# A change to a kernel

A Trainium2 kernel in raw Bass. Each change is traced through the code before it is run; then its result is given, and at the end why.

## The inputs

From the reference program:

~~~python
D_MODEL = 1024
BATCH = 1
SEQ = 256
DEPTH = 1
DEC_BATCH = 8
DEC_SEQ = 4
PAST_LEN = 256
PAGE_SIZE = 128
HEAD_DIM = 64
MIX_WIDTH = D_MODEL
SB_WIDTH = MIX_WIDTH // 2
NSA_WIDTH = MIX_WIDTH - SB_WIDTH
H_SB = SB_WIDTH // HEAD_DIM
H_NSA = NSA_WIDTH // HEAD_DIM
KV_GROUPS = 2
HPG = H_NSA // KV_GROUPS
COMP_BLOCK = 32
COMP_STRIDE = 16
COMP_HID = 128
SEL_BLOCK = 64
TOP_N = 8
WINDOW = 512
Q_BLOCK = 128
PEER_HEADS = 8
N_KEYS = 128
N_EXPERTS = N_KEYS * N_KEYS
PEER_TOPK = 16
D_KEY = 256
TOK_CHUNK = 256
ALPHA = (2.0 * DEPTH) ** 0.25
BETA = (8.0 * DEPTH) ** -0.25
LN_EPS = 1e-5
NEG = -1e30
FORCE = 1e4
SCALE = HEAD_DIM ** -0.5
OFF_SBKV = SB_WIDTH
OFF_QB = 3 * SB_WIDTH
OFF_NSAKV = OFF_QB + NSA_WIDTH
OFF_WIN = OFF_NSAKV + 4 * KV_GROUPS * HEAD_DIM
OFF_GATE = OFF_WIN + 2 * KV_GROUPS * HEAD_DIM
IN_COLS = OFF_GATE + 3 * H_NSA
kernel_name = 'hybrid_stickbreak_nsa_peer_step'
_drawn_inputs = setup_inputs
def setup_inputs(seed: int = 0) -> dict:
    key = jax.random.key(seed)
    ks = jax.random.split(key, 20)
    nrm = lambda k, shape, scale: jax.random.normal(k, shape, jnp.float32) * scale
    n_pages = PAST_LEN // PAGE_SIZE
    n_used = DEC_BATCH * n_pages
    n_pool = n_used + max(1, n_used // 4)
    win_buf = min(WINDOW, PAST_LEN)
    page_table = jax.random.permutation(ks[0], n_pool)[:n_used].reshape(DEC_BATCH, n_pages).astype(jnp.int32)
    return {
        'x_prompt': nrm(ks[1], (BATCH, SEQ, D_MODEL), 1.0),
        'x_sample': nrm(ks[2], (DEC_BATCH, DEC_SEQ, D_MODEL), 1.0),
        'cache_sb_kv': nrm(ks[3], (DEPTH, n_pool, PAGE_SIZE, 2, H_SB, HEAD_DIM), 1.0),
        'cache_nsa_kv': nrm(ks[4], (DEPTH, n_pool, PAGE_SIZE, 4, KV_GROUPS, HEAD_DIM), 1.0),
        'cache_win_kv': nrm(ks[5], (DEPTH, DEC_BATCH, win_buf, 2, KV_GROUPS, HEAD_DIM), 1.0),
        'page_table': page_table,
        'w_in': nrm(ks[6], (DEPTH, D_MODEL, IN_COLS), D_MODEL ** -0.5),
        'cmp_pe': nrm(ks[7], (DEPTH, 2, COMP_BLOCK, HEAD_DIM), 0.1),
        'cmp_w1': nrm(ks[8], (DEPTH, 2, COMP_BLOCK, HEAD_DIM, COMP_HID), (COMP_BLOCK * HEAD_DIM) ** -0.5),
        'cmp_w2': nrm(ks[9], (DEPTH, 2, COMP_HID, HEAD_DIM), COMP_HID ** -0.5),
        'mix_norm_g': 1.0 + nrm(ks[10], (DEPTH, MIX_WIDTH), 0.02),
        'w_out': nrm(ks[11], (DEPTH, MIX_WIDTH, D_MODEL), BETA * MIX_WIDTH ** -0.5),
        'ln1_g': 1.0 + nrm(ks[12], (DEPTH, D_MODEL), 0.02),
        'ln1_b': nrm(ks[13], (DEPTH, D_MODEL), 0.02),
        'peer_w_q': nrm(ks[14], (DEPTH, D_MODEL, PEER_HEADS * D_KEY), D_MODEL ** -0.5),
        'peer_sub_keys': nrm(ks[15], (DEPTH, PEER_HEADS, 2, N_KEYS, D_KEY // 2), (D_KEY // 2) ** -0.5),
        'peer_u': nrm(ks[16], (DEPTH, N_EXPERTS, D_MODEL), D_MODEL ** -0.5),
        'peer_v': nrm(ks[17], (DEPTH, N_EXPERTS, D_MODEL), BETA),
        'ln2_g': 1.0 + nrm(ks[18], (DEPTH, D_MODEL), 0.02),
        'ln2_b': nrm(ks[19], (DEPTH, D_MODEL), 0.02),
    }
def setup_inputs(seed=0):
    import zlib
    import numpy as np
    out = dict(_drawn_inputs(seed))
    spreads = {}
    factors = {}
    for name, (base, spread) in spreads.items():
        noise = np.random.default_rng([zlib.crc32(name.encode()), seed]).standard_normal(out[name].shape)
        drawn = base * np.exp(spread * noise) if base else spread * noise
        out[name] = __import__('jax').numpy.asarray(drawn.astype(out[name].dtype))
    for name, factor in factors.items():
        out[name] = (out[name] * factor).astype(out[name].dtype)
    return out
~~~

## The kernel

This version passes the check below. Parts that the changes do not touch are left out, as marked.

~~~python
from contextlib import ExitStack
import numpy as np
import concourse.bass as bass
from concourse import mybir
F32 = mybir.dt.float32
F32R = mybir.dt.float32r
I32 = mybir.dt.int32
U32 = mybir.dt.uint32
ALU = mybir.AluOpType
ACT = mybir.ActivationFunctionType
AX = mybir.AxisListType.X
D = 1024
KD = D // 128
TP = 256
NB = 8
TS = 4
T = TP + NB * TS
TOK = [(0, 128), (128, 128), (256, 32)]
PAST = 256
PAGES = NB * 2
HD = 64
# ... lines 22 to 25 left out
NC_ = 15
NSEQ = 1 + NB
ZT = 23
KA, VA, QB, CK, SK, SV, WK, WV, GT = 4, 8, 12, 16, 18, 19, 20, 21, 22
NE = 128
# ... lines 31 to 50 left out
    bias = np.zeros((128, 8, 2, NC_))
    mask = np.zeros((128, 2, NC_))
    for tt in range(2):
# ... lines 54 to 61 left out
    tab = np.zeros((128, 2, PAST + 32))
# ... lines 63 to 86 left out
    order, at, parts = {}, 0, []
# ... lines 88 to 95 left out
NLIVE = sum(CONST[n][1] for n in ("ident", "ones", "iota", "rowoff", "rowlen"))
def trunk(nc, xT, w_in, w_gate, w_out, w_q, keysT, uT, v, w1, pe_cmp, w2, vecs, cache_sb, cache_nsa,
# ... lines 98 to 100 left out
    with ctx:
# ... lines 102 to 104 left out
        def at(name, shape, where, dt=F32):
            return nc.alloc_sbuf_tensor_at(name, [shape[0]] + list(shape[1:]), dt, offset=base + 4 * where)
# ... lines 107 to 116 left out
        vec = at("vec", [128, 5, KD], bump(5 * KD))
# ... lines 118 to 122 left out
        at_w1 = bump(4096)
# ... lines 124 to 126 left out
        xTs = at("xTs", [128, KD, T], at_x)
# ... lines 128 to 141 stand in the diff
        ckT = at("ckT", [128, NSEQ, NC_], o)
# ... lines 143 to 147 left out
        qbd_a = at("qbd_a", [128, 4, NB, 8], o)
        o += 256
        qbd_b = at("qbd_b", [128, NB, 32], o)
# ... lines 151 to 155 left out
        grow = at("grow", [128, 2, 3], o)
        gtmp = at("gtmp", [128, 2, 24], o + 16)
# ... lines 158 to 163 left out
        gnat = at("gnat", [128, 3, 24], rest + 176)
        zb = at("zb", [128, 768], at_cmp)
        lb = at("lb", [128, 768], at_cmp + 768)
        sp_ = at("sp_", [128, 768], at_cmp + 1536)
# ... lines 168 to 185 stand in the diff
        h_hi = at("h_hi", [128, KD, T], at_h, F32R)
        h_lo = at("h_lo", [128, KD, T], at_con + NLIVE, F32R)
# ... lines 188 to 192 left out
        sT = at("sT", [128, 3, 16, 128], at_a + 2048)
# ... lines 194 to 220 left out
        yT = at("yT", [128, KD, T], at_a)
        a_dram = nc.dram_tensor("activations", [NE, 128, T], F32, kind="Internal").ap()
        ps = ctx.enter_context(nc.psum_tensor("ps", [128, 8, 512], F32))
        def k(name, rows=128):
            a, n = CONST[name]
            return con[0:rows, a:a + n]
        def sem(name):
            return ctx.enter_context(nc.semaphore(name))
        con_in, x_in, small_in, pt_in, page_in, win_in, keys_in = map(
            sem, ("con_in", "x_in", "small_in", "pt_in", "page_in", "win_in", "keys_in"))
        full = [sem(f"ring_full{r}") for r in range(4)]
        z_mm, z_sb, v_mm, v_sb, gate_sb, q_ready, cmp_ready, zero_done = map(sem, (
            "z_mm", "z_sb", "v_mm", "v_sb", "gate_sb", "q_ready", "cmp_ready", "zero_done"))
        cb_mm, ch_mm, ch_sb, ckv_mm, ckv_sb = map(sem, ("cb_mm", "ch_mm", "ch_sb", "ckv_mm", "ckv_sb"))
        sb_qk, sb_zc, sb_ln, sb_sp, sb_tri, sb_arg, sb_w, sb_pv, sb_o = map(sem, (
            "sb_qk", "sb_zc", "sb_ln", "sb_sp", "sb_tri", "sb_arg", "sb_w", "sb_pv", "sb_o"))
        ss_qk, ss_ln, ss_sp, ss_tri, ss_arg, ss_w, ss_pv, ss_o = map(sem, (
            "ss_qk", "ss_ln", "ss_sp", "ss_tri", "ss_arg", "ss_w", "ss_pv", "ss_o"))
        nc_qk, nc_s, nc_e, nc_p, nc_t, nc_pt = map(sem, ("nc_qk", "nc_s", "nc_e", "nc_p", "nc_t", "nc_pt"))
        np_qk, np_s, np_e, np_p, np_t, np_pt, np_pv, np_o = map(sem, (
            "np_qk", "np_s", "np_e", "np_p", "np_t", "np_pt", "np_pv", "np_o"))
        ns_qk, ns_z, ns_t, ns_s, ns_e, ns_p, ns_tb, ns_pt, ns_pv, ns_o = map(sem, (
# ... lines 243 to 249 stand in the diff
        u_act, one_ready, g_mm, g_sb = map(sem, ("u_act", "one_ready", "g_mm", "g_sb"))
        spill = [sem(f"spill{r}") for r in range(2)]
        a_full = [sem(f"a_full{r}") for r in range(4)]
        y_mul, y_h, y_l = map(sem, ("y_mul", "y_h", "y_l"))
        dve_link, act_link = map(sem, ("dve_link", "act_link"))
        out_y, out_kv, out_win = map(sem, ("out_y", "out_kv", "out_win"))
        N_IN, N_OUT, N_Q = GT, KD, 16
# ... lines 257 to 261 left out
        M_U, M_V = N_Q, N_Q + NE
        U_ALONE = NE - T // 8
# ... lines 264 to 269 left out
        def _(sp):
# ... lines 271 to 303 left out
            sp.wait_ge(g_mm, 2 + T // 2)
            for r in range(4):
                sp.dma_start(a_in[:, r, :], a_dram[r]).then_inc(a_full[r], 16)
            with sp.Fori(1, NE // 4) as i:
                for r in range(4):
                    sp.wait_ge(part_lo, 8 * i + 2 * (M_V + r - 3))
# ... lines 310 to 318 stand in the diff
        def _(pool):
# ... lines 320 to 328 left out
            for b in range(NB):
                for p in range(2):
# ... lines 331 to 336 left out
                    pool.dma_start(nsk[:, n, :], src(cache_nsa).rearrange("a p c -> (a p) c")).then_inc(page_in, 16)
            pool.dma_start(win_out[:, 0:PAST - TS, :], win_rows[:, TS:PAST, :]).then_inc(out_win, 16)
            pool.wait_ge(z_sb, 4 + ZT)
            pool.dma_start(kv_out[:, 0:8, :], zT[:, KA:KA + 8, :]).then_inc(out_kv, 16)
            pool.dma_start(kv_out[:, 8:14, :], zT[:, CK:CK + 6, :]).then_inc(out_kv, 16)
# ... lines 342 to 350 stand in the diff
            mm = nc.tensor.matmul
            ident = k("ident")
# ... lines 353 to 417 left out
            def sb_scores(h):
                if h >= 2:
                    pe.wait_ge(sb_zc, h - 1)
                hp, half = h // 2, slice((h % 2) * HD, (h % 2 + 1) * HD)
# ... lines 422 to 435 left out
            def sb_values(h):
                pe.wait_ge(sb_w, h + 1)
                hp, x = h // 2, (h % 2) * 384
                if h % 2 == 0 and hp >= 2:
                    pe.wait_ge(sb_o, hp - 1)
                half = slice((h % 2) * HD, (h % 2 + 1) * HD)
# ... lines 442 to 447 left out
            sb_sums(0)
# ... lines 449 to 468 stand in the diff
            mm(ps[:, 3, 0:256], k("negones"), sp_[:, 256:512], start=False, stop=False)
            mm(ps[:, 3, 0:256], k("negones", 32), sp_[0:32, 512:768], start=False, stop=False)
# ... lines 471 to 509 stand in the diff
                    ins = mm(ps[:, b, 128:384], zT[half, QB + r, 128:256], zT[half, kt, 0:256],
                             start=True, stop=True)
                ins.then_inc(np_qk, 1)
            def np_turn(n):
# ... lines 514 to 519 stand in the diff
                                                  pb[:, n % 2, br, c * 128:(c + 1) * 128], ident)
                ins.then_inc(np_t, 1)
            def np_values(n):
# ... lines 523 to 573 stand in the diff
                        nc.tensor.transpose(ps[:, 2 + br, p * 256 + w * 128:p * 256 + (w + 1) * 128],
                                            spb[:, br, w, p * 128:(p + 1) * 128], ident)
                    nc.tensor.transpose(ps[0:32, 0, br * 256 + w * 128:br * 256 + (w + 1) * 128],
                                        spb[:, br, w, 256:288], ident)
# ... lines 578 to 583 stand in the diff
                c = slice(b * 32, (b + 1) * 32)
# ... lines 585 to 603 left out
            def norm_sums(n, x):
                for c in range(KD):
# ... lines 606 to 613 stand in the diff
            def parts(slot, x_hi, x_lo, c, bank, start, stop):
# ... lines 615 to 619 left out
            def project_parts(slot, bank, lows, between=lambda kd: None):
                for kd in range(KD):
                    if kd % 4 == 0:
                        pe.wait_ge(part_lo, lows[kd // 4])
                    ins = parts(slot, h_hi[:, kd, :], h_lo[:, kd, :], kd, bank, kd == 0, kd == KD - 1)
                    if kd % 4 == 3:
                        ins.then_inc(w_mm, 1)
                    between(kd)
            def halves(i, m):
                return 8 * i + (2 * m + 1), 8 * i + (2 * m + 2)
# ... lines 630 to 636 left out
            for tt, (t0, n) in enumerate(TOK):
                if tt:
                    pe.wait_ge(s_sb, tt)
                for c in range(16):
# ... lines 641 to 652 stand in the diff
                for tt, (t0, n) in enumerate(TOK):
# ... lines 654 to 692 left out
        def _(act):
            A = nc.scalar.activation
            done = [0]
            def link(ins):
                done[0] += 1
                ins.then_inc(act_link, 1)
                act.wait_ge(act_link, done[0])
# ... lines 700 to 742 left out
            def sb_exp(h):
# ... lines 744 to 747 left out
                A(wb[:, x], ab[:, x], ACT.Exp).then_inc(sb_w, 1)
            sb_soft(0)
            for h in range(8):
                if h + 1 < 8:
                    sb_soft(h + 1)
# ... lines 753 to 759 stand in the diff
                link(A(lb[rows, c], ps[rows, b, 0:w], ACT.Abs))
            for rows, c, b in parts:
                link(A(lb[rows, c], lb[rows, c], ACT.Exp, scale=-1.0))
# ... lines 763 to 779 stand in the diff
                x = (n % 2) * 16
                for br in range(2):
                    for tt, c in enumerate((slice(0, 128), slice(128, 384))):
                        y = x + 2 * br + tt
                        ins = A(pb[:, n % 2, br, c], pb[:, n % 2, br, c], ACT.Exp, bias=sm[:, y:y + 1],
                                accum_out=sm[:, y + 4:y + 5])
                ins.then_inc(np_e, 1)
            np_exp(0)
# ... lines 788 to 830 stand in the diff
                    act.wait_ge(w_mm, used)
                x = slice(0, D) if half is None else slice(half * D // 2, (half + 1) * D // 2)
                nc.scalar.copy(w_hi[slot][:, x], ring[:, ring_slot, x]).then_inc(part_hi, 2 if half is None else 1)
# ... lines 834 to 836 left out
            for m in range(N_Q):
# ... lines 838 to 847 stand in the diff
                act.wait_ge(w_mm, 8 * i + 2 * (M_U + first + r + 1))
                if first + r >= 2:
                    act.wait_ge(spill[r % 2], 32 * i + 16 * ((first + r) // 2))
                A(u_out[:, r % 2, :], ps[:, r, 0:T], ACT.Gelu_apprx_tanh).then_inc(u_act, 1)
            def high_then_gelu(i, r, first=0):
# ... lines 853 to 860 stand in the diff
            act.wait_ge(rt_exp_in, 3)
            for tt, (t0, n) in enumerate(TOK):
                A(pick[0:n, tt, 2, :], pick[0:n, tt, 2, :], ACT.Exp).then_inc(rt_exp, 1)
# ... lines 864 to 897 left out
                highs_down(0, j)
# ... lines 899 to 905 stand in the diff
            done = [0]
            def link(ins):
                done[0] += 1
                ins.then_inc(dve_link, 1)
                dve.wait_ge(dve_link, done[0])
# ... lines 911 to 920 left out
            for g in range(2):
                half = slice(g * HD, (g + 1) * HD)
# ... lines 923 to 957 left out
            dve.wait_ge(ss_ln, 1)
            dve.wait_ge(sb_tri, 8)
            V.scalar_tensor_tensor(sp_[:, 0:512], zb[:, 0:512], 0.0, lb[:, 0:512], ALU.max, ALU.add)
# ... lines 961 to 986 stand in the diff
            link(V.tensor_tensor(v4, v4, cm, ALU.mult))
# ... lines 988 to 990 left out
            gate = gnat[:, 0:2, :].rearrange("p w (h b) -> p h w b", b=3)
# ... lines 992 to 997 stand in the diff
                dve.wait_ge(np_qk, n + 1)
# ... lines 999 to 1009 left out
            def np_scale(n):
# ... lines 1011 to 1018 left out
                for br in range(2):
                    for tt, c in enumerate((slice(0, 128), slice(128, 384))):
                        y = x + 8 + 2 * br + tt
                        ins = V.tensor_scalar(pb[:, n % 2, br, c], pb[:, n % 2, br, c], sm[:, y:y + 1], None, ALU.mult)
# ... lines 1023 to 1062 stand in the diff
                ins = V.tensor_copy(oT[half, 4:8, TP:T].rearrange("p r (b t) -> p b r t", t=TS),
                                    ps[half, 4, 0:256].rearrange("p (b g r t) -> p b g r t", g=2, r=4, t=TS)[:, :, g, :, :])
# ... lines 1065 to 1068 left out
            V.tensor_scalar(rrow[:, :], ps[:, 1, 0:T], 1.0 / 512, EPS, ALU.mult, ALU.add).then_inc(rm_sd, 1)
            dve.wait_ge(rm_sd, 2)
            V.reciprocal(srow[:, :], srow[:, :])
            link(V.reciprocal(rrow[:, :], rrow[:, :]))
# ... lines 1073 to 1099 stand in the diff
                V.tensor_tensor(w_lo[slot][:, x], ring[:, ring_slot, x], w_hi[slot][:, x].bitcast(F32),
                                ALU.subtract).then_inc(part_lo, 2 if half is None else 1)
# ... lines 1102 to 1218 left out
                lows_down(0, NE - 4 + r, r < 3)
# ... lines 1220 to 1230 stand in the diff
    np_ = lambda a: np.asarray(a)
# ... lines 1232 to 1293 left out
~~~

## The check

Each version is built for the chip and then run in the instruction-level simulator with its race detector on. The run must end, and the outputs must be finite and agree with the reference within bounds. A version can fail by a data race, a semaphore race, a deadlock, NaN or inf, wrong values, a read of memory that it has not written, or a refusal by the build. The simulator fills memory that was never written with NaN and refuses most reads of bytes that still belong to an earlier tile.

## Change 1, to the kernel above

~~~diff
--- before.py
+++ after.py
@@ -128,14 +128,17 @@
         vnat = at("vnat", [128, 3, 6, 128], at_h)
         o = at_a
         kvs = at("kvs", [128, PAGES, 1024], o)
-        winkv = at("winkv", [128, NB, 512], o)
         o += PAGES * 1024
         nsk = at("nsk", [128, PAGES, 256], o)
         o += PAGES * 256
         at_cmp = o
+        winkv = at("winkv", [128, NB, 512], at_cmp + 4096)
+        zss = at("zss", [128, 2, 512], at_cmp + 8192)
+        ptss = at("ptss", [128, 2, 512], at_cmp + 8192)
         cmpT = at("cmpT", [128, 2 * NSEQ, 2, 128], o)
         o += 2 * 2 * NSEQ * 128
         zT = at("zT", [128, ZT, T], o)
+        spb = at("spb", [128, 2, 2, PAST + 32], o + VA * T)
         o += ZT * T
         oT = at("oT", [128, KD, T], o)
         o += KD * T
@@ -168,18 +171,15 @@
         ab = at("ab", [128, 768], at_cmp + 2304)
         wb = at("wb", [128, 768], at_cmp + 3072)
         ptc = at("ptc", [NC_, 8, TP], at_cmp)
-        sc_ = at("sc_", [128, 16, NC_], at_cmp + 2048)
-        ptcs = at("ptcs", [NC_, 256], at_cmp + 2304)
-        zcs = at("zcs", [NC_, 256], at_cmp + 2560)
-        ssc = at("ssc", [128, 2, NC_], at_cmp + 2816)
-        sm = at("sm", [128, 160], at_cmp + 2880)
-        zns = at("zns", [32, 2, 256], at_cmp + 3072)
-        ptns = at("ptns", [32, 2, 256], at_cmp + 3584)
+        sc_ = at("sc_", [128, 16, NC_], at_cmp + 3840)
+        zns = at("zns", [32, 2, 256], at_w1 + 3072)
+        ptns = at("ptns", [32, 2, 256], at_w1 + 3072)
+        zcs = at("zcs", [NC_, 256], at_w1 + 3584)
+        ptcs = at("ptcs", [NC_, 256], at_w1 + 3584)
+        ssc = at("ssc", [128, 2, NC_], at_w1 + 3840)
+        sm = at("sm", [128, 160], at_w1 + 3872)
         pb = at("pb", [128, 2, 2, 384], at_w1)
         ptb = at("ptb", [128, 2, 2, 384], at_w1 + 1536)
-        spb = at("spb", [128, 2, 2, PAST + 32], at_w1)
-        zss = at("zss", [128, 2, 512], at_w1 + 1152)
-        ptss = at("ptss", [128, 2, 512], at_w1 + 2176)
         sqb = at("sqb", [128, KD, T], at_w1)
         srow = at("srow", [128, T], at_w1 + 2304)
         rrow = at("rrow", [128, T], at_w1 + 2592)
@@ -243,7 +243,8 @@
             "ns_qk", "ns_z", "ns_t", "ns_s", "ns_e", "ns_p", "ns_tb", "ns_pt", "ns_pv", "ns_o"))
         rm_sq, rm_mm, rm_sd, rm_on = map(sem, ("rm_sq", "rm_mm", "rm_sd", "rm_on"))
         m_mm, m_pre = map(sem, ("m_mm", "m_pre"))
-        ln_mm, ln_c, ln_sq, ln_v, ln_sd, ln_h = map(sem, ("ln_mm", "ln_c", "ln_sq", "ln_v", "ln_sd", "ln_h"))
+        ln_mm, ln_c, ln_sq, ln_v, ln_sd, ln_g, ln_h = map(sem, (
+            "ln_mm", "ln_c", "ln_sq", "ln_v", "ln_sd", "ln_g", "ln_h"))
         h_h, h_l, q_sb, s_mm, s_sb = map(sem, ("h_h", "h_l", "q_sb", "s_mm", "s_sb"))
         part_hi, part_lo, w_mm = map(sem, ("part_hi", "part_lo", "w_mm"))
         rt_exp_in, rt_exp, rt_pick, rt_t, rt_slot = map(sem, ("rt_exp_in", "rt_exp", "rt_pick", "rt_t", "rt_slot"))
@@ -310,9 +311,10 @@
                     sp.dma_start(ring[:, (AT_V + r) % 4, :], tile(v, i, r)).then_inc(full[(AT_V + r) % 4], 16)
                     sp.wait_ge(y_l, 4 * i + r - 3)
                     sp.dma_start(a_in[:, r, :], tile(a_dram, i, r)).then_inc(a_full[r], 16)
-            sp.wait_ge(ln_h, 2 * KD)
-            sp.dma_start(y_out, yT[:, :, :]).then_inc(out_y, 16)
-            sp.wait_ge(out_y, 16)
+            for c in range(0, KD, 2):
+                sp.wait_ge(ln_h, c + 2)
+                sp.dma_start(y_out[:, c:c + 2, :], sqb[:, c:c + 2, :]).then_inc(out_y, 16)
+            sp.wait_ge(out_y, 16 * KD // 2)
             sp.wait_ge(out_kv, 32)
             sp.wait_ge(out_win, 48)
         @block.gpsimd
@@ -342,9 +344,9 @@
             pool.wait_ge(v_sb, 3)
             pool.dma_start(win_out[:, PAST - TS:PAST, 0:128], knat[:, :]).then_inc(out_win, 16)
             pool.dma_start(win_out[:, PAST - TS:PAST, 128:256], vnat[0:32, 2, 5, :]).then_inc(out_win, 16)
-            pool.wait_ge(ss_pv, 1)
+            pool.wait_ge(ch_mm, 2)
             pool.dma_start(winkv[:, :, :], win_kv).then_inc(win_in, 16)
-            pool.wait_ge(ln_h, KD)
+            pool.wait_ge(h_l, KD)
             pool.dma_start(keys[:, :, :], keysT).then_inc(keys_in, 16)
         @block.tensor
         def _(pe):
@@ -449,20 +451,35 @@
             for h in range(8):
                 if h + 2 < 8:
                     sb_scores(h + 2)
+                for p in range(2):
+                    for hp in range(4):
+                        c = p * 256 + hp * 64 + h * 8
+                        mm(ps[:, 0, c:c + 8], kvs[:, 2 * h + p, hp * 128:(hp + 1) * 128], qbd_a[:, hp, h, :],
+                           start=True, stop=True)
                 if h + 1 < 8:
                     sb_sums(h + 1)
                 sb_values(h)
-            pe.wait_ge(sb_zc, 8)
-            for p in range(2):
-                for b in range(NB):
-                    for hp in range(4):
-                        c = p * 256 + hp * 64 + b * 8
-                        mm(ps[:, 1, c:c + 8], kvs[:, 2 * b + p, hp * 128:(hp + 1) * 128], qbd_a[:, hp, b, :],
-                           start=True, stop=True)
             for hp in range(4):
-                ins = mm(ps[0:32, 2, hp * 64:(hp + 1) * 64], zT[:, KA + hp, TP:T],
+                ins = mm(ps[0:32, 7, hp * 64:(hp + 1) * 64], zT[:, KA + hp, TP:T],
                          qbd_a[:, hp, :, :], start=True, stop=True)
             ins.then_inc(ss_qk, 1)
+            pe.wait_ge(sb_o, 4)
+            for h in range(8):
+                r, g = h % 4, slice((h // 4) * HD, (h // 4 + 1) * HD)
+                for tt in range(2):
+                    c = (2 * r + tt) * 16
+                    ins = mm(ps[:, 5 + h // 4, c:c + NC_], zT[g, QB + r, tt * 128:(tt + 1) * 128], ckT[g, 0, :],
+                             start=True, stop=True)
+            ins.then_inc(nc_qk, 1)
+            pe.wait_ge(sb_zc, 8)
+            pe.wait_ge(win_in, 16)
+            def ns_scores(b):
+                for p in range(2):
+                    c = p * 256 + b * 32
+                    mm(ps[:, 1, c:c + 32], nsk[:, 2 * b + p, 0:128], qbd_b[:, b, :], start=True, stop=True)
+                    mm(ps[:, 2, c:c + 32], winkv[:, b, p * 128:(p + 1) * 128], qbd_b[:, b, :], start=True, stop=True)
+            for b in range(5):
+                ns_scores(b)
             pe.wait_ge(ss_sp, 1)
             pe.wait_ge(sb_arg, 8)
             mm(ps[:, 3, 0:512], k("negtri"), sp_[:, 0:512], start=True, stop=False)
@@ -471,39 +488,43 @@
             mm(ps[:, 3, 256:512], k("negones", 32), sp_[0:32, 512:768], start=False, stop=True)
             mm(ps[0:32, 4, 0:256], k("negtri", 32)[:, 0:32], sp_[0:32, 512:768], start=True, stop=False)
             mm(ps[0:32, 4, 0:256], ident[0:32, 0:32], k("blockn", 32), start=False, stop=True).then_inc(ss_tri, 1)
-            pe.wait_ge(ss_w, 1)
-            for hp in range(4):
-                mm(ps[:, 7, hp * 64:(hp + 1) * 64], vnat[0:32, 2, hp, :], wb[0:32, 512 + hp * 64:576 + hp * 64],
-                   start=True, stop=False)
-                for b in range(NB):
-                    for p in range(2):
-                        c = hp * 64 + b * 8
-                        ins = mm(ps[:, 7, c:c + 8], kvs[:, 2 * b + p, 512 + hp * 128:640 + hp * 128],
-                                 wb[:, p * 256 + c:p * 256 + c + 8], start=False, stop=(b == NB - 1 and p == 1))
-            ins.then_inc(ss_pv, 1)
-            pe.wait_ge(sb_o, 4)
-            pe.wait_ge(ss_o, 1)
-            for h in range(8):
-                r, g = h % 4, slice((h // 4) * HD, (h // 4 + 1) * HD)
-                for tt in range(2):
-                    c = (2 * r + tt) * 16
-                    ins = mm(ps[:, 6 + h // 4, c:c + NC_], zT[g, QB + r, tt * 128:(tt + 1) * 128], ckT[g, 0, :],
-                             start=True, stop=True)
-            ins.then_inc(nc_qk, 1)
+            for b in range(5, NB):
+                ns_scores(b)
+            for b in range(NB):
+                mm(ps[0:NC_, 0, b * 32:(b + 1) * 32], ckT[:, 1 + b, :], qbd_b[:, b, :], start=True, stop=True)
+            for br, kt in enumerate((SK, WK)):
+                ins = mm(ps[0:32, 7, br * 256:(br + 1) * 256], zT[:, kt, TP:T], qbd_b[:, :, :], start=True, stop=True)
+            ins.then_inc(ns_qk, 1)
             pe.wait_ge(nc_p, 1)
+            pe.wait_ge(ss_arg, 1)
             for h in range(8):
                 for tt in range(2):
-                    ins = nc.tensor.transpose(ps[0:NC_, h // 2, (h % 2) * 256 + tt * 128:(h % 2) * 256 + (tt + 1) * 128],
+                    ins = nc.tensor.transpose(ps[0:NC_, 3 + h // 2, (h % 2) * 256 + tt * 128:(h % 2) * 256 + (tt + 1) * 128],
                                               sc_[:, 2 * h + tt, :], ident)
             ins.then_inc(nc_t, 1)
+            pe.wait_ge(ns_z, 1)
+            for w in range(2):
+                nc.tensor.transpose(ps[:, 2, w * 16:w * 16 + NC_], zcs[:, w * 128:(w + 1) * 128], ident[0:NC_, 0:NC_])
+            pe.wait_ge(nc_pt, 1)
+            for w in range(2):
+                mm(ps[:, 3, w * 24:(w + 1) * 24], k("selrow", 32)[:, w * 128:(w + 1) * 128], gnat[0:32, 2, :],
+                   start=True, stop=True)
+            for br in range(2):
+                for w in range(2):
+                    b = 4 + 2 * br + w
+                    for p in range(2):
+                        nc.tensor.transpose(ps[:, b, p * 128:(p + 1) * 128],
+                                            zss[:, br, p * 256 + w * 128:p * 256 + (w + 1) * 128], ident)
+                    ins = nc.tensor.transpose(ps[:, b, 256:288], zns[:, br, w * 128:(w + 1) * 128], ident[0:32, 0:32])
+            ins.then_inc(ns_t, 1)
             HEADS = [(n // 2, n % 2) for n in range(8)]
             def np_scores(n):
                 r, g = HEADS[n]
                 half = slice(g * HD, (g + 1) * HD)
-                if n < 2:
-                    pe.wait_ge(nc_pt, 1)
-                else:
+                if n >= 2:
                     pe.wait_ge(np_s, n - 1)
+                elif n == 1:
+                    pe.wait_ge(ns_s, 1)
                 for br, kt in enumerate((SK, WK)):
                     b = 2 * (n % 2) + br
                     mm(ps[:, b, 0:128], zT[half, QB + r, 0:128], zT[half, kt, 0:128], start=True, stop=True)
@@ -514,6 +535,8 @@
                 pe.wait_ge(np_p, n + 1)
                 if n >= 1:
                     pe.wait_ge(np_pt, n)
+                else:
+                    pe.wait_ge(ns_s, 1)
                 for br in range(2):
                     for c in range(3):
                         ins = nc.tensor.transpose(ps[:, 4 + br, c * 128:(c + 1) * 128],
@@ -523,51 +546,42 @@
                 r, g = HEADS[n]
                 half = slice(g * HD, (g + 1) * HD)
                 h = g * 4 + r
-                b = 6 + r % 2
+                b = 6
                 pe.wait_ge(np_pt, n + 1)
-                if g == 0 and r >= 2:
-                    pe.wait_ge(np_o, r - 1)
+                if g == 0 and r >= 1:
+                    pe.wait_ge(np_o, r)
                 mm(ps[half, b, 0:256], cv[:, 0, half], ptc[:, h, :], start=True, stop=False)
                 for br in range(2):
                     mm(ps[half, b, 0:256], vnat[:, 0, 4 + br, half], ptb[:, n % 2, br, 0:256], start=False, stop=False)
                     ins = mm(ps[half, b, 128:256], vnat[:, 1, 4 + br, half], ptb[:, n % 2, br, 256:384],
                              start=False, stop=br == 1)
                 ins.then_inc(np_pv, 1)
+            def ss_values(n):
+                hp = n // 2
+                if n % 2 == 0:
+                    mm(ps[:, 7, hp * 64:(hp + 1) * 64], vnat[0:32, 2, hp, :], wb[0:32, 512 + hp * 64:576 + hp * 64],
+                       start=True, stop=False)
+                for b in range(n % 2 * 4, n % 2 * 4 + 4):
+                    for p in range(2):
+                        c = hp * 64 + b * 8
+                        ins = mm(ps[:, 7, c:c + 8], kvs[:, 2 * b + p, 512 + hp * 128:640 + hp * 128],
+                                 wb[:, p * 256 + c:p * 256 + c + 8], start=False, stop=(b == NB - 1 and p == 1))
+                if n == 7:
+                    ins.then_inc(ss_pv, 1)
             np_scores(0)
             np_scores(1)
+            pe.wait_ge(ss_w, 1)
             for n in range(9):
                 if n < 8:
                     np_turn(n)
                 if n + 2 < 8:
                     np_scores(n + 2)
+                if n < 8:
+                    ss_values(n)
                 if n >= 1:
                     np_values(n - 1)
-            pe.wait_ge(win_in, 16)
+            pe.wait_ge(ns_p, 1)
             pe.wait_ge(np_s, 8)
-            for b in range(NB):
-                for p in range(2):
-                    c = p * 256 + b * 32
-                    mm(ps[:, 0, c:c + 32], nsk[:, 2 * b + p, 0:128], qbd_b[:, b, :], start=True, stop=True)
-                    mm(ps[:, 1, c:c + 32], winkv[:, b, p * 128:(p + 1) * 128], qbd_b[:, b, :], start=True, stop=True)
-                mm(ps[0:NC_, 3, b * 32:(b + 1) * 32], ckT[:, 1 + b, :], qbd_b[:, b, :], start=True, stop=True)
-            for br, kt in enumerate((SK, WK)):
-                ins = mm(ps[0:32, 2, br * 256:(br + 1) * 256], zT[:, kt, TP:T], qbd_b[:, :, :], start=True, stop=True)
-            ins.then_inc(ns_qk, 1)
-            pe.wait_ge(ns_z, 1)
-            pe.wait_ge(np_o, 4)
-            for br in range(2):
-                for w in range(2):
-                    b = 4 + 2 * br + w
-                    for p in range(2):
-                        nc.tensor.transpose(ps[:, b, p * 128:(p + 1) * 128],
-                                            zss[:, br, p * 256 + w * 128:p * 256 + (w + 1) * 128], ident)
-                    nc.tensor.transpose(ps[:, b, 256:288], zns[:, br, w * 128:(w + 1) * 128], ident[0:32, 0:32])
-            for w in range(2):
-                nc.tensor.transpose(ps[:, 0, w * 16:w * 16 + NC_], zcs[:, w * 128:(w + 1) * 128], ident[0:NC_, 0:NC_])
-                ins = mm(ps[:, 1, w * 24:(w + 1) * 24], k("selrow", 32)[:, w * 128:(w + 1) * 128], gnat[0:32, 2, :],
-                         start=True, stop=True)
-            ins.then_inc(ns_t, 1)
-            pe.wait_ge(ns_p, 1)
             for w in range(2):
                 for br in range(2):
                     for p in range(2):
@@ -578,6 +592,7 @@
                 ins = nc.tensor.transpose(ps[0:NC_, 1, w * 128:(w + 1) * 128], ssc[:, w, :], ident)
             ins.then_inc(ns_tb, 1)
             pe.wait_ge(ns_pt, 1)
+            pe.wait_ge(np_pt, 8)
             for br in range(2):
                 mm(ps[:, 4, 0:256], vnat[0:32, 2, 4 + br, :], ptns[:, br, :], start=br == 0, stop=False)
             for b in range(NB):
@@ -606,8 +621,8 @@
                     pe.wait_ge(m_pre, KD * n + c + 1)
                     ins = mm(ps[:, 0, 0:T], k("ones"), x[:, c, :], start=c == 0, stop=c == KD - 1)
                 ins.then_inc(ln_mm, 1)
-                pe.wait_ge(ln_sq, n + 1)
                 for c in range(KD):
+                    pe.wait_ge(ln_sq, KD * n + c + 1)
                     ins = mm(ps[:, 1, 0:T], k("ones"), sqb[:, c, :], start=c == 0, stop=c == KD - 1)
                 ins.then_inc(ln_v, 1)
             norm_sums(0, xTs)
@@ -641,12 +656,16 @@
                     ins = mm(ps[0:n, 4 + c // 4, (c % 4) * 128:(c % 4 + 1) * 128], qT[:, c, t0:t0 + n],
                              keys[:, c, :], start=True, stop=True)
                 ins.then_inc(s_mm, 1)
+                if tt < 2:
+                    for r in (2 * tt, 2 * tt + 1):
+                        pe.wait_ge(u_act, r + 1)
+                        project_parts(r, r, halves(0, M_U + r))
             def experts_up(first, last):
                 with pe.Fori(first, last) as i:
                     for r in range(4):
                         pe.wait_ge(u_act, 4 * i + r + 1)
                         project_parts(r, r, halves(i, M_U + r))
-            experts_up(0, U_ALONE // 4 - 1)
+            experts_up(1, U_ALONE // 4 - 1)
             pe.wait_ge(rt_pick, 3)
             pe.wait_ge(s_sb, 3)
             for c in range(3):
@@ -753,7 +772,7 @@
                 sb_exp(h)
             act.wait_ge(ss_qk, 1)
             act.wait_ge(sb_arg, 8)
-            parts = ((slice(0, 128), slice(0, 512), 1), (slice(0, 32), slice(512, 768), 2))
+            parts = ((slice(0, 128), slice(0, 512), 0), (slice(0, 32), slice(512, 768), 7))
             for rows, c, b in parts:
                 w = c.stop - c.start
                 nc.scalar.copy(zb[rows, c], ps[rows, b, 0:w])
@@ -763,17 +782,20 @@
             for rows, c, b in parts:
                 ins = A(lb[rows, c], lb[rows, c], ACT.Ln, bias=1.0)
             ins.then_inc(ss_ln, 1)
+            act.wait_ge(nc_s, 1)
+            A(sc_[:, :, :], sc_[:, :, :], ACT.Exp).then_inc(nc_e, 1)
             act.wait_ge(ss_arg, 1)
             act.wait_ge(sb_pv, 8)
             for rows, c, b in parts:
                 ins = A(wb[rows, c], ab[rows, c], ACT.Exp)
             ins.then_inc(ss_w, 1)
-            act.wait_ge(nc_s, 1)
-            A(sc_[:, :, :], sc_[:, :, :], ACT.Exp).then_inc(nc_e, 1)
+            act.wait_ge(ns_qk, 1)
+            nc.scalar.copy(zss[:, :, :], ps[:, 1:3, :])
+            nc.scalar.copy(zns[:, :, :], ps[0:32, 7, :].rearrange("p (a b) -> p a b", b=256))
+            nc.scalar.copy(zcs[:, :], ps[0:NC_, 0, 0:256]).then_inc(ns_z, 1)
             act.wait_ge(nc_t, 1)
-            act.wait_ge(ss_pv, 1)
             for m in range(4):
-                ins = nc.scalar.copy(ptc[:, 2 * m:2 * m + 2, :], ps[0:NC_, m, :].rearrange("p (h t) -> p h t", t=256))
+                ins = nc.scalar.copy(ptc[:, 2 * m:2 * m + 2, :], ps[0:NC_, 3 + m, :].rearrange("p (h t) -> p h t", t=256))
             ins.then_inc(nc_pt, 1)
             def np_exp(n):
                 act.wait_ge(np_s, n + 1)
@@ -788,43 +810,43 @@
             for n in range(8):
                 if n + 1 < 8:
                     np_exp(n + 1)
+                if n == 1:
+                    act.wait_ge(ns_s, 1)
+                    for w in range(2):
+                        for br in range(2):
+                            y = 64 + 2 * br + w
+                            A(spb[:, br, w, :], spb[:, br, w, :], ACT.Exp, bias=sm[:, y:y + 1], accum_out=sm[:, y + 8:y + 9])
+                        y = 64 + 4 + w
+                        ins = A(ssc[:, w, :], ssc[:, w, :], ACT.Exp, bias=sm[:, y:y + 1], accum_out=sm[:, y + 8:y + 9])
+                    ins.then_inc(ns_e, 1)
                 act.wait_ge(np_t, n + 1)
                 if n >= 2:
                     act.wait_ge(np_pv, n - 1)
                 nc.scalar.copy(ptb[:, n % 2, :, :], ps[:, 4:6, 0:384]).then_inc(np_pt, 1)
-            act.wait_ge(ns_qk, 1)
-            nc.scalar.copy(zss[:, :, :], ps[:, 0:2, :])
-            nc.scalar.copy(zns[:, :, :], ps[0:32, 2, :].rearrange("p (a b) -> p a b", b=256))
-            nc.scalar.copy(zcs[:, :], ps[0:NC_, 3, 0:256]).then_inc(ns_z, 1)
-            act.wait_ge(ns_s, 1)
-            for w in range(2):
-                for br in range(2):
-                    y = 64 + 2 * br + w
-                    A(spb[:, br, w, :], spb[:, br, w, :], ACT.Exp, bias=sm[:, y:y + 1], accum_out=sm[:, y + 8:y + 9])
-                y = 64 + 4 + w
-                ins = A(ssc[:, w, :], ssc[:, w, :], ACT.Exp, bias=sm[:, y:y + 1], accum_out=sm[:, y + 8:y + 9])
-            ins.then_inc(ns_e, 1)
             act.wait_ge(ns_tb, 1)
             nc.scalar.copy(ptss[:, :, :], ps[:, 2:4, :])
             nc.scalar.copy(ptns[:, :, :], ps[0:32, 0, :].rearrange("p (a b) -> p a b", b=256))
             nc.scalar.copy(ptcs[:, :], ps[0:NC_, 1, 0:256]).then_inc(ns_pt, 1)
             act.wait_ge(ns_o, 1)
+            act.wait_ge(ss_o, 1)
+            act.wait_ge(np_o, 4)
             A(sqb[:, :, :], oT[:, :, :], ACT.Square).then_inc(rm_sq, 1)
             act.wait_ge(rm_mm, 1)
             act.wait_ge(rm_sd, 1)
             A(srow[:, :], srow[:, :], ACT.Sqrt)
             A(rrow[:, :], rrow[:, :], ACT.Sqrt).then_inc(rm_sd, 1)
-            def norm_act(n, x):
-                act.wait_ge(ln_c, n + 1)
-                A(sqb[:, :, :], x[:, :, :], ACT.Square).then_inc(ln_sq, 1)
+            def norm_act(n, x, b, out, done):
+                for c in range(KD):
+                    act.wait_ge(ln_c, KD * n + c + 1)
+                    A(sqb[:, c, :], x[:, c, :], ACT.Square).then_inc(ln_sq, 1)
                 act.wait_ge(ln_sd, 2 * n + 1)
                 A(srow[:, :], srow[:, :], ACT.Sqrt).then_inc(ln_sd, 1)
-            norm_act(0, xTs)
+                for c in range(KD):
+                    act.wait_ge(ln_g, KD * n + c + 1)
+                    A(out[:, c, :], x[:, c, :], ACT.Identity, bias=vec[:, b, c:c + 1]).then_inc(done, 1)
             act.wait_ge(out_win, 48)
             act.wait_ge(out_kv, 32)
-            for c in range(KD):
-                act.wait_ge(ln_h, c + 1)
-                nc.scalar.copy(h_hi[:, c, :], xTs[:, c, :]).then_inc(h_h, 1)
+            norm_act(0, xTs, 2, h_hi, h_h)
             def high(ring_slot, arrived, slot, half=None, used=None):
                 act.wait_ge(full[ring_slot], arrived)
                 if used is not None:
@@ -838,10 +860,6 @@
                 high(*filled(AT_Q + m + 3), (m + 3) % 4, used=2 * m if m else None)
                 act.wait_ge(w_mm, 2 * (m + 1))
                 nc.scalar.copy(qT[:, m, :], ps[:, m % 4, 0:T]).then_inc(q_sb, 1)
-            for tt, (t0, n) in enumerate(TOK):
-                act.wait_ge(s_mm, tt + 1)
-                nc.scalar.copy(sT[0:n, tt, :, :].rearrange("p (a b) c -> p a (b c)", b=4),
-                               ps[0:n, 4:8, :]).then_inc(s_sb, 1)
             act.sem_inc(u_act, 4)
             act.sem_inc(g_sb, 4)
             def gelu(i, r, first=0):
@@ -853,8 +871,13 @@
                 slot, value = filled(AT_U + first + r + 3)
                 high(slot, 16 * i + value, (r + 3) % 4, used=8 * i + 2 * (M_U + first + r))
                 gelu(i, r, first)
-            for r in range(4):
-                high_then_gelu(0, r)
+            for tt, (t0, n) in enumerate(TOK):
+                act.wait_ge(s_mm, tt + 1)
+                nc.scalar.copy(sT[0:n, tt, :, :].rearrange("p (a b) c -> p a (b c)", b=4),
+                               ps[0:n, 4:8, :]).then_inc(s_sb, 1)
+                if tt < 2:
+                    high_then_gelu(0, 2 * tt)
+                    high_then_gelu(0, 2 * tt + 1)
             with act.Fori(0, U_ALONE // 4 - 3) as i:
                 for r in range(4):
                     high_then_gelu(i, r, 4)
@@ -899,7 +922,7 @@
             with act.Fori(0, NE // 4 - 1) as i:
                 for j in range(4, 8):
                     highs_down(i, j)
-            norm_act(1, yT)
+            norm_act(1, yT, 4, sqb, ln_h)
         @block.vector
         def _(dve):
             V = nc.vector
@@ -961,26 +984,20 @@
             link(V.scalar_tensor_tensor(sp_[0:32, 512:768], zb[0:32, 512:768], 0.0, lb[0:32, 512:768],
                                         ALU.max, ALU.add))
             V.tensor_tensor(sp_[0:32, 512:768], sp_[0:32, 512:768], k("keepn", 32), ALU.mult).then_inc(ss_sp, 1)
-            dve.wait_ge(ss_tri, 1)
-            dve.wait_ge(sb_w, 8)
-            V.tensor_tensor(ab[:, 0:512], zb[:, 0:512], ps[:, 3, 0:512], ALU.add)
-            V.tensor_tensor(ab[0:32, 512:768], zb[0:32, 512:768], ps[0:32, 4, 0:256], ALU.add).then_inc(ss_arg, 1)
-            dve.wait_ge(ss_pv, 1)
-            for g in range(2):
-                half = slice(g * HD, (g + 1) * HD)
-                ins = V.tensor_copy(oT[half, 0:4, TP:T].rearrange("p h (b t) -> p h b t", t=TS),
-                                    ps[half, 7, 0:256].rearrange("p (h b g t) -> p h b g t", h=4, b=NB, g=2)[:, :, :, g, :])
-            ins.then_inc(ss_o, 1)
             dve.wait_ge(nc_qk, 1)
             for g in range(2):
                 ins = V.tensor_tensor(sc_[:, 8 * g:8 * g + 8, :],
-                                      ps[:, 6 + g, 0:128].rearrange("p (a b) -> p a b", b=16)[:, :, 0:NC_],
+                                      ps[:, 5 + g, 0:128].rearrange("p (a b) -> p a b", b=16)[:, :, 0:NC_],
                                       k("cbias").rearrange("p (a b) -> p a b", b=NC_)[:, 8 * g:8 * g + 8, :], ALU.add)
             link(ins)
             mx, tot = sm[:, 96:112], sm[:, 112:128]
             wide = lambda a: a.unsqueeze(2).to_broadcast([128, 16, NC_])
             link(V.tensor_reduce(mx, sc_[:, :, :], AX, ALU.max))
             V.tensor_tensor(sc_[:, :, :], sc_[:, :, :], wide(mx), ALU.subtract).then_inc(nc_s, 1)
+            dve.wait_ge(ss_tri, 1)
+            dve.wait_ge(sb_w, 8)
+            V.tensor_tensor(ab[:, 0:512], zb[:, 0:512], ps[:, 3, 0:512], ALU.add)
+            V.tensor_tensor(ab[0:32, 512:768], zb[0:32, 512:768], ps[0:32, 4, 0:256], ALU.add).then_inc(ss_arg, 1)
             dve.wait_ge(nc_e, 1)
             v4 = sc_[:, :, :].rearrange("p (h w) n -> p h w n", w=2)
             cm = k("cmask").rearrange("p (w n) -> p w n", n=NC_).unsqueeze(1).to_broadcast([128, 8, 2, NC_])
@@ -992,6 +1009,20 @@
             link(V.tensor_tensor(mx.rearrange("p (h w) -> p h w", w=2), tot.rearrange("p (h w) -> p h w", w=2),
                                  gate[:, :, :, 0], ALU.mult))
             V.tensor_tensor(sc_[:, :, :], sc_[:, :, :], wide(mx), ALU.mult).then_inc(nc_p, 1)
+            dve.wait_ge(ns_t, 1)
+            dve.wait_ge(out_kv, 32)
+            tab = k("stab").rearrange("p (w s) -> p w s", w=2)
+            for br in range(2):
+                V.tensor_tensor(spb[:, br, :, :], ps[:, 4 + 2 * br:6 + 2 * br, 0:PAST + 32], tab, ALU.add)
+            V.tensor_tensor(ssc[:, :, :], ps[:, 2, 0:32].rearrange("p (w n) -> p w n", n=16)[:, :, 0:NC_],
+                            k("sctab").unsqueeze(1).to_broadcast([128, 2, NC_]), ALU.add)
+            g3 = gtmp[:, :, :].rearrange("p w (h b) -> p w h b", b=3)
+            link(V.tensor_tensor(g3, ps[:, 3, 0:48].rearrange("p (w h b) -> p w h b", h=8, b=3),
+                                 k("rowhead").unsqueeze(1).unsqueeze(3).to_broadcast([128, 2, 8, 3]), ALU.mult))
+            V.tensor_reduce(sm[:, 64:68].rearrange("p (b w) -> p b w", w=2), spb[:, :, :, :], AX, ALU.max, negate=True)
+            V.tensor_reduce(grow[:, :, :], gtmp[:, :, :].rearrange("p w (h b) -> p w b h", b=3), AX, ALU.add)
+            link(V.tensor_reduce(sm[:, 68:70], ssc[:, :, :], AX, ALU.max, negate=True))
+            V.tensor_copy(sm[:, 88:90], sm[:, 68:70]).then_inc(ns_s, 1)
             HEADS = [(n // 2, n % 2) for n in range(8)]
             def np_bias(n):
                 r, g = HEADS[n]
@@ -1023,40 +1054,36 @@
                 ins.then_inc(np_p, 1)
             def np_out(r):
                 dve.wait_ge(np_pv, 2 * r + 2)
-                V.tensor_copy(oT[:, 4 + r, 0:256], ps[:, 6 + r % 2, 0:256]).then_inc(np_o, 1)
+                V.tensor_copy(oT[:, 4 + r, 0:256], ps[:, 6, 0:256]).then_inc(np_o, 1)
+            def ns_scale():
+                dve.wait_ge(ns_e, 1)
+                link(V.reciprocal(sm[:, 72:78], sm[:, 72:78]))
+                V.tensor_tensor(sm[:, 80:84].rearrange("p (b w) -> p b w", w=2),
+                                sm[:, 72:76].rearrange("p (b w) -> p b w", w=2),
+                                grow[:, :, 1:3].rearrange("p w b -> p b w"), ALU.mult)
+                link(V.tensor_tensor(sm[:, 84:86], sm[:, 76:78], grow[:, :, 0], ALU.mult))
+                for w in range(2):
+                    for br in range(2):
+                        y = 80 + 2 * br + w
+                        V.tensor_scalar(spb[:, br, w, :], spb[:, br, w, :], sm[:, y:y + 1], None, ALU.mult)
+                    ins = V.tensor_scalar(ssc[:, w, :], ssc[:, w, :], sm[:, 84 + w:85 + w], None, ALU.mult)
+                ins.then_inc(ns_p, 1)
             np_bias(0)
             for n in range(8):
                 if n + 1 < 8:
                     np_bias(n + 1)
                 np_scale(n)
+                if n == 1:
+                    ns_scale()
                 if n in (3, 5, 7):
                     np_out((n - 3) // 2)
             np_out(3)
-            dve.wait_ge(ns_t, 1)
-            tab = k("stab").rearrange("p (w s) -> p w s", w=2)
-            for br in range(2):
-                V.tensor_tensor(spb[:, br, :, :], ps[:, 4 + 2 * br:6 + 2 * br, 0:PAST + 32], tab, ALU.add)
-            V.tensor_tensor(ssc[:, :, :], ps[:, 0, 0:32].rearrange("p (w n) -> p w n", n=16)[:, :, 0:NC_],
-                            k("sctab").unsqueeze(1).to_broadcast([128, 2, NC_]), ALU.add)
-            g3 = gtmp[:, :, :].rearrange("p w (h b) -> p w h b", b=3)
-            link(V.tensor_tensor(g3, ps[:, 1, 0:48].rearrange("p (w h b) -> p w h b", h=8, b=3),
-                                 k("rowhead").unsqueeze(1).unsqueeze(3).to_broadcast([128, 2, 8, 3]), ALU.mult))
-            V.tensor_reduce(sm[:, 64:68].rearrange("p (b w) -> p b w", w=2), spb[:, :, :, :], AX, ALU.max, negate=True)
-            V.tensor_reduce(grow[:, :, :], gtmp[:, :, :].rearrange("p w (h b) -> p w b h", b=3), AX, ALU.add)
-            link(V.tensor_reduce(sm[:, 68:70], ssc[:, :, :], AX, ALU.max, negate=True))
-            V.tensor_copy(sm[:, 88:90], sm[:, 68:70]).then_inc(ns_s, 1)
-            dve.wait_ge(ns_e, 1)
-            link(V.reciprocal(sm[:, 72:78], sm[:, 72:78]))
-            V.tensor_tensor(sm[:, 80:84].rearrange("p (b w) -> p b w", w=2),
-                            sm[:, 72:76].rearrange("p (b w) -> p b w", w=2),
-                            grow[:, :, 1:3].rearrange("p w b -> p b w"), ALU.mult)
-            link(V.tensor_tensor(sm[:, 84:86], sm[:, 76:78], grow[:, :, 0], ALU.mult))
-            for w in range(2):
-                for br in range(2):
-                    y = 80 + 2 * br + w
-                    V.tensor_scalar(spb[:, br, w, :], spb[:, br, w, :], sm[:, y:y + 1], None, ALU.mult)
-                ins = V.tensor_scalar(ssc[:, w, :], ssc[:, w, :], sm[:, 84 + w:85 + w], None, ALU.mult)
-            ins.then_inc(ns_p, 1)
+            dve.wait_ge(ss_pv, 1)
+            for g in range(2):
+                half = slice(g * HD, (g + 1) * HD)
+                ins = V.tensor_copy(oT[half, 0:4, TP:T].rearrange("p h (b t) -> p h b t", t=TS),
+                                    ps[half, 7, 0:256].rearrange("p (h b g t) -> p h b g t", h=4, b=NB, g=2)[:, :, :, g, :])
+            ins.then_inc(ss_o, 1)
             dve.wait_ge(ns_pv, 1)
             for g in range(2):
                 half = slice(g * HD, (g + 1) * HD)
@@ -1073,27 +1100,27 @@
             for c in range(KD):
                 V.scalar_tensor_tensor(oT[:, c, :], oT[:, c, :], vec[:, 0, c:c + 1], (srow, rrow)[c // 4][:, :],
                                        ALU.mult, ALU.mult).then_inc(rm_on, 1)
-            def norm(n, x, g, b):
-                wide = lambda a: a.unsqueeze(1).to_broadcast([128, KD, T])
+            def norm(n, x, g):
                 dve.wait_ge(ln_mm, n + 1)
                 link(V.tensor_scalar(srow[:, :], ps[:, 0, 0:T], 1.0 / D, None, ALU.mult))
-                V.tensor_tensor(x[:, :, :], x[:, :, :], wide(srow[:, :]), ALU.subtract).then_inc(ln_c, 1)
+                for c in range(KD):
+                    V.tensor_tensor(x[:, c, :], x[:, c, :], srow[:, :], ALU.subtract).then_inc(ln_c, 1)
                 dve.wait_ge(ln_v, n + 1)
                 V.tensor_scalar(srow[:, :], ps[:, 1, 0:T], 1.0 / D, EPS, ALU.mult, ALU.add).then_inc(ln_sd, 1)
                 dve.wait_ge(ln_sd, 2 * n + 2)
                 link(V.reciprocal(rrow[:, :], srow[:, :]))
-                link(V.tensor_tensor(x[:, :, :], x[:, :, :], wide(rrow[:, :]), ALU.mult))
                 for c in range(KD):
-                    V.tensor_scalar(x[:, c, :], x[:, c, :], vec[:, g, c:c + 1], vec[:, b, c:c + 1],
-                                    ALU.mult, ALU.add).then_inc(ln_h, 1)
+                    V.scalar_tensor_tensor(x[:, c, :], x[:, c, :], vec[:, g, c:c + 1], rrow[:, :],
+                                           ALU.mult, ALU.mult).then_inc(ln_g, 1)
             for c in range(KD):
                 dve.wait_ge(m_mm, c + 1)
                 V.scalar_tensor_tensor(xTs[:, c, :], xTs[:, c, :], ALPHA, ps[:, 4 + c % 4, 0:T],
                                        ALU.mult, ALU.add).then_inc(m_pre, 1)
-            norm(0, xTs, 1, 2)
+            norm(0, xTs, 1)
             for c in range(KD):
                 dve.wait_ge(h_h, c + 1)
-                V.tensor_tensor(h_lo[:, c, :], xTs[:, c, :], h_hi[:, c, :].bitcast(F32), ALU.subtract).then_inc(h_l, 1)
+                V.scalar_tensor_tensor(h_lo[:, c, :], xTs[:, c, :], vec[:, 2, c:c + 1], h_hi[:, c, :].bitcast(F32),
+                                       ALU.add, ALU.subtract).then_inc(h_l, 1)
             def low(highs, ring_slot, slot, half=None):
                 dve.wait_ge(part_hi, highs)
                 x = slice(0, D) if half is None else slice(half * D // 2, (half + 1) * D // 2)
@@ -1220,11 +1247,11 @@
             V.tensor_tensor(yT[:, :, :], h_hi[:, :, :].bitcast(F32), h_lo[:, :, :].bitcast(F32), ALU.add
                             ).then_inc(y_mul, 1)
             dve.wait_ge(y_mul, NE + 1)
-            dve.wait_ge(w_mm, 2 * (M_V + NE))
             for c in range(KD):
+                dve.wait_ge(w_mm, 2 * (M_V + NE) - 1 + c // 4)
                 V.scalar_tensor_tensor(yT[:, c, :], yT[:, c, :], ALPHA, ps[:, c, 0:T],
                                        ALU.mult, ALU.add).then_inc(m_pre, 1)
-            norm(1, yT, 3, 4)
+            norm(1, yT, 3)
 def lay_out(x_prompt, x_sample, cache_sb_kv, cache_nsa_kv, cache_win_kv, page_table, w_in, cmp_pe, cmp_w1,
             cmp_w2, mix_norm_g, w_out, ln1_g, ln1_b, peer_w_q, peer_sub_keys, peer_u, peer_v, ln2_g, ln2_b):
     f = np.ascontiguousarray
~~~

### Trace

1. The diff in order.
 - Layout: `winkv` moves from the `kvs` start to `at_cmp + 4096`. `zss` and `ptss` move to `at_cmp + 8192`. `spb` moves to the zT start plus `VA * T`. `sc_`, `zns`, `ptns`, `zcs`, `ptcs`, `ssc` and `sm` are re-placed.
 - Semaphores: `ln_g` is added.
 - SP: y_out is stored in four pieces from `sqb`.
 - Pool: the winkv load waits `ch_mm >= 2` instead of `ss_pv >= 1`; the keys load waits `h_l >= KD`.
 - PE: sample scores join the sb loop in bank 0. nc scores go to banks 5 and 6, ns scores to banks 1, 2, 0 and 7. ns transposes come before np. `ss_values` runs inside np, and np values use bank 6 only. `ln_sq` is counted per chunk, and the first expert trip is interleaved with the key scores.
 - ACT and DVE: matching reorders. norm is split per chunk, with the bias added on ACT. h_lo is formed by add then subtract.

2. Layout in 4-byte words from `at_cmp`. `cmpT` has shape [128, 2*NSEQ, 2, 128] with NSEQ = 9, so 18*256 = 4608 words, 0 to 4608. The advance `o += 2 * 2 * NSEQ * 128` is also 4608. `zT` therefore starts at 4608 with ZT*T = 23*288 = 6624 words and ends at 11232. Tile j of zT starts at 4608 + 288j: KA = 4 at 5760, VA = 8 at 6912, QB = 12 at 8064, CK = 16 at 9216.

3. `spb` is 2*2*288 = 1152 words at 6912, so 6912 to 8064. It covers exactly VA tiles 8 to 11. DVE waits `out_kv >= 32` before writing it, so the store of those tiles has finished.

4. `winkv` is NB*512 = 4096 words at 4096, so 4096 to 8192. That takes the last 512 words of cmpT, zT tiles 0 to 11 whole, and words 0 to 127 of tile 12 (QB). Is zT dead by the time the load lands? The load is `pool.dma_start(winkv[:, :, :], win_kv).then_inc(win_in, 16)`, behind `pool.wait_ge(ch_mm, 2)`. By its name that semaphore marks the compression hidden matmuls, which read cmpT. The old wait, `ss_pv >= 1`, came after all stick-breaking work.

5. Readers of zT tiles 4 to 11 on the same queue. Pool issues `pool.dma_start(kv_out[:, 0:8, :], zT[:, KA:KA + 8, :]).then_inc(out_kv, 16)` after `z_sb >= 4 + ZT`. It then issues the second kv_out, waits `v_sb >= 3`, issues two win_out stores, waits `ch_mm >= 2` and issues winkv. The only pool waits from kv_out to winkv are v_sb and ch_mm; none is on out_kv. The Trainium skill's DMA page says DMAs through the same engine or queue are not ordered and that the completion semaphore is the ordering available. The store reads words 5760 to 8064 and the load writes 4096 to 8192. Can ch_mm carry out_kv's completion indirectly? Its producer is PE. The printed out_kv waits are SP's at the end, ACT's before `norm_act(0, ...)`, and DVE's after ns_t, which itself follows win_in through PE. None of those precedes ch_mm. So a DMA read and a DMA write of the same SBUF bytes are unordered.

6. Readers of zT on PE. `ss_qk` is produced by `mm(ps[0:32, 7, ...], zT[:, KA + hp, TP:T], qbd_a[:, hp, :, :], ...)`, after the whole sb loop. The nc block reads `zT[g, QB + r, tt * 128:(tt + 1) * 128]`; r = 0, tt = 0 is words 8064 to 8192, inside winkv. PE reaches `pe.wait_ge(win_in, 16)` only after both blocks. Nothing makes the winkv write wait for these reads, because ch_mm is an earlier PE stage unless it is raised after them. The nc block reads ckT, the result of compression (ckv_mm comes after ch_mm), so ch_mm >= 2 comes before the nc block. The winkv write is thus also unordered with the read of QB + 0. The sb_scores lines are left out, but the ss_qk line alone shows the K tiles are still live.

7. `zss` is 1024 words at 8192, so 8192 to 9216: words 128 to 287 of zT tile 12 and all of tiles 13 to 15. ACT writes it after `ns_qk`. PE then waits ns_z and ns_t's sources, and only afterwards runs `np_scores`, with `mm(ps[:, b, 0:128], zT[half, QB + r, 0:128], ...)`. Is there another copy of the prompt queries? np_scores reads zT itself for r = 0 to 3. With r = 1, tile 13 at 8352 now holds sample scores. This is ordered through ns_z, so it corrupts values rather than racing. r = 0 reads winkv data in its first 128 columns and zss in the next 128.

8. Deadlock check of the reorder. DVE raises nc_s before waiting ss_tri. ACT exponentiates sc_ after ss_ln, then waits ss_arg. PE passes nc_qk before ss_sp. In the np loop at n = 1, ACT waits ns_s, which DVE raised before np_bias(0). DVE's `ns_scale` waits ns_e, which ACT raises after np_exp(2); np_exp(2) needs np_s = 3, raised by np_bias(2) before ns_scale. No cycle appears.

9. Small buffers at `at_w1`: pb takes 0 to 1536, ptb 1536 to 3072, zns and ptns 3072 to 3584, zcs and ptcs 3584 to 3840, ssc 3840 to 3870, sm 3872 to 4032. All are inside the 4096 words. ptns reuses zns only after ns_t and ns_tb, when the transposes have read it. No collision here.

10. The norm tail. `ln_g` reaches 8 per norm, ACT's Identity with the vec bias writes h_hi or sqb, and SP waits `ln_h >= c + 2` per pair. The final `out_y` target is 16*4 = 64, which equals `16 * KD // 2`. sqb chunks are overwritten only after ln_g, which follows ln_v, so the sum of squares has read them. These counts agree.

11. Weighing. Step 5 holds on the printed lines alone for any schedule: the kv_out store and the winkv load touch the same zT bytes with no completion wait. Step 6 adds PE reads against the same DMA. Step 7's fault comes later in the run. The race detector should therefore report first, on the winkv load over live zT.

Verdict before the run: it fails with a data race (chance of passing: 4 in 100).

### Result

The version failed with a data race.

~~~text
RaceCondition: Single-core race (core 0)
WRITE(winkv_57) without proper synchronization with prior op READ(zT_61) which is DVE instruction #11, but this WRITE is only synchronized with DVE instructions through #8. The current op is SDMA packets on SWDGE queue 0 (qPoolDynamic) engines 0,1,2,3,4,5,6,7,8,9,10,11,12,13,14,15 (#59 on engine 0).
Prior Instruction I-3734 : DVE TensorCopy wait:S[zero_done]>=1 out=[dt.float32@qbd_a_67_set:[[256, 64], [8, 32], [1, 4]]] in=[dt.float32@zT_61_set+256:[[6624, 64], [288, 4], [1, 32]]] 
Current Instruction I-790 :  PL DMACopy wait:S[ch_mm]>=2 out=[dt.float32@winkv_57_set:[[4096, 128], [1, 4096]]] in=[dt.float32@in_win_kv_dram_set:[[4096, 128], [1, 4096]]] queue=qPoolDynamic mode=Copy oob_is_err=True cce_op=AluOpType.bypass single_packet=False ant_dge_precooked=False  update:S[win_in]+=16
~~~

## Trying a fix

Step 4 found the overlap. The message's `winkv_57` load, behind `ch_mm>=2`, covers DVE only through #8; DVE #11 is still copying `zT_61` into `qbd_a_67`. `zss`/`ptss` share the misplacement. Key halves of `kvs`, dead after `ss_qk`, fit all three.

~~~diff
--- before.py
+++ after.py
@@ -133,7 +133,7 @@
         o += PAGES * 256
         at_cmp = o
-        winkv = at("winkv", [128, NB, 512], at_cmp + 4096)
-        zss = at("zss", [128, 2, 512], at_cmp + 8192)
-        ptss = at("ptss", [128, 2, 512], at_cmp + 8192)
+        winkv = kvs[:, 0:NB, 0:512]
+        zss = kvs[:, NB:NB + 2, 0:512]
+        ptss = kvs[:, NB:NB + 2, 0:512]
         cmpT = at("cmpT", [128, 2 * NSEQ, 2, 128], o)
         o += 2 * 2 * NSEQ * 128
@@ -345,5 +345,5 @@
             pool.dma_start(win_out[:, PAST - TS:PAST, 0:128], knat[:, :]).then_inc(out_win, 16)
             pool.dma_start(win_out[:, PAST - TS:PAST, 128:256], vnat[0:32, 2, 5, :]).then_inc(out_win, 16)
-            pool.wait_ge(ch_mm, 2)
+            pool.wait_ge(ss_qk, 1)
             pool.dma_start(winkv[:, :, :], win_kv).then_inc(win_in, 16)
             pool.wait_ge(h_l, KD)
~~~

The last key matmul precedes `ss_qk`, so the load overwrites only dead halves; the values at columns 512 to 1023 stay for `ss_values`. `zss` follows `ns_qk`, and `ptss` follows `ns_tb`. PE raises `ss_qk` before it waits for `win_in`, so no cycle arises, and no space is added. The remaining risk is what the first race hid: bank 0 inside the stick-breaking loop and the interleaved first expert trip both rest on left-out lines. A pass is likelier than not. Chance of passing: 77 in 100.

The patched version passed the check.

The run confirms that the patched version passes the check; it was not run on a chip. The patch cures the fault: the three buffers lie on bytes whose last reader precedes the write. The `winkv` load now waits for PE's whole stick-breaking loop, although pages 0 to 7 have their last key read at `h == 3`, before `ss_qk`. Neither hunk was tested alone.

## Why change 1 failed

The rule follows from the message: a write must come after every earlier read of its bytes, through a chain of waits or an explicit drain wherever no engine's or ring's own order puts it there. The previous kernel had one: `winkv` lay at the start of `kvs`, behind `ss_pv >= 1`. The Trainium skill's TensorE page states that matmuls complete in program order, so `ss_qk` supplies that chain for the key halves. A chip would be harmed by the failing version (not run): after `win_in`, `np_scores` still reads `zT[half, QB + r, 0:128]`, whose r = 0 words 8064 to 8192 lie under `winkv`.

The trace in hindsight. Steps 4 and 6 decided it: `winkv` over live `zT`, its load behind `ch_mm` instead of `ss_pv`. The message names a partner that the trace did not list, the DVE copy into `qbd_a`; the PE reads of step 6 are not reported by this run. Step 5, which step 11 repeats, goes too far: within one ring a later packet's write comes after an earlier packet's read, so only packets on different engines leave the kv_out store and the `winkv` load unordered, and this run reports no such race. The place of `ch_mm` among PE's stages in steps 4 to 6 rested on its name, since its producer is left out; the message confirms only that the load is ordered after DVE through #8. Step 7's corruption by `zss` was not reached; the patched version has neither it nor the kv_out overlap, since `zss` and `ptss` lie in `kvs` as well.

To carry over. When a DMA buffer is moved onto another tensor's bytes and its wait is made earlier, list every reader and writer of the covered words on each engine and queue, and check that the waits before the load, or the ring's own order for a read, place it after each one.
